# A change to a kernel

A Trainium2 kernel in Tile for eight cores. Each change is traced through the code before it is run; then its result is given, and at the end why.

## The inputs

From the reference program:

~~~python
D_MODEL = 1024
BATCH = 1
SEQ = 256
DEPTH = 1
MIX_WIDTH = D_MODEL
HEAD_DIM = 64
ATTN_WIDTH = MIX_WIDTH // 2
N_ATTN_HEADS = ATTN_WIDTH // HEAD_DIM
CONV_WIDTH = MIX_WIDTH - ATTN_WIDTH
CONV_GROUPS = 8
CONV_KERNEL = 31
MOBA_BLOCK = 256
MOBA_TOPK = 3
Q_CHUNK = 32
N_BUCKETS = 32
MAX_DISTANCE = 1024
FFN_HIDDEN = 2816
FFN_CONV = 3
EPS = 1e-6
NEG = -1e30
kernel_name = "hymba_moba_conformer_convffn_adaln"
_drawn_inputs = setup_float32
def setup_float32(seed: int = 0) -> dict:
    key = jax.random.key(0)
    ks = jax.random.split(key, 20)
    D, F = D_MODEL, FFN_HIDDEN
    n_in = 3 * ATTN_WIDTH + 2 * CONV_WIDTH
    nrm = jax.random.normal
    f32 = jnp.float32
    return {
        "x": nrm(ks[0], (BATCH, SEQ, D), f32),
        "c": nrm(ks[1], (BATCH, D), f32),
        "rel_bias": 0.5 * nrm(ks[2], (N_ATTN_HEADS, N_BUCKETS), f32),
        "ada_w": 0.5 * D ** -0.5 * nrm(ks[3], (DEPTH, D, 6 * D), f32),
        "ada_b": 0.02 * nrm(ks[4], (DEPTH, 6 * D), f32),
        "norm1_g": 1.0 + 0.05 * nrm(ks[5], (DEPTH, D), f32),
        "w_in": D ** -0.5 * nrm(ks[6], (DEPTH, D, n_in), f32),
        "q_norm_g": 1.0 + 0.05 * nrm(ks[7], (DEPTH, HEAD_DIM), f32),
        "k_norm_g": 1.0 + 0.05 * nrm(ks[8], (DEPTH, HEAD_DIM), f32),
        "conv_dw_w": CONV_KERNEL ** -0.5 * nrm(ks[9], (DEPTH, CONV_KERNEL, CONV_WIDTH), f32),
        "conv_dw_b": 0.02 * nrm(ks[10], (DEPTH, CONV_WIDTH), f32),
        "conv_norm_g": 1.0 + 0.05 * nrm(ks[11], (DEPTH, CONV_WIDTH), f32),
        "conv_norm_b": 0.02 * nrm(ks[12], (DEPTH, CONV_WIDTH), f32),
        "w_out": MIX_WIDTH ** -0.5 * nrm(ks[13], (DEPTH, MIX_WIDTH, D), f32),
        "norm2_g": 1.0 + 0.05 * nrm(ks[14], (DEPTH, D), f32),
        "w_up": D ** -0.5 * nrm(ks[15], (DEPTH, D, 2 * F), f32),
        "ffn_dw_w": FFN_CONV ** -0.5 * nrm(ks[16], (DEPTH, FFN_CONV, 2 * F), f32),
        "ffn_dw_b": 0.02 * nrm(ks[17], (DEPTH, 2 * F), f32),
        "w_down": F ** -0.5 * nrm(ks[18], (DEPTH, F, D), f32),
    }
def setup_float32(seed=0):
    import zlib
    import numpy as np
    out = dict(_drawn_inputs(seed))
    spreads = {}
    factors = {'rel_bias': 2.933,
     'ada_b': 2.775,
     'norm1_g': 6.585,
     'q_norm_g': 8.0,
     'k_norm_g': 8.0,
     'conv_dw_b': 8.0,
     'conv_norm_g': 7.189,
     'conv_norm_b': 29.733,
     'norm2_g': 3.757,
     'ffn_dw_b': 8.0}
    for name, (base, spread) in spreads.items():
        noise = np.random.default_rng([zlib.crc32(name.encode()), seed]).standard_normal(out[name].shape)
        drawn = base * np.exp(spread * noise) if base else spread * noise
        out[name] = __import__('jax').numpy.asarray(drawn.astype(out[name].dtype))
    for name, factor in factors.items():
        out[name] = (out[name] * factor).astype(out[name].dtype)
    return out
def setup_inputs():
    return {k: jnp.asarray(v).astype(jnp.bfloat16) for k, v in setup_float32(0).items()}
~~~

## The kernel

This version passes the check below.

~~~python
import numpy as np
import concourse.bass as bass
from concourse import mybir
AF = mybir.ActivationFunctionType
ALU = mybir.AluOpType
AX = mybir.AxisListType
BF = mybir.dt.bfloat16
FH = mybir.dt.float16
F32 = mybir.dt.float32
ALL8 = ("core_a", "core_b", "hbm")
BUCKET_STARTS = [0, 1, 2, 3, 4, 5, 6, 7, 8, 9, 10, 11, 12, 13, 14, 15, 16, 21, 27, 35, 46, 59, 77, 99, 128, 166, 216]
EPS = 1e-6
def input_shard_spec():
    return {
        "c": (None, ALL8),
        "rel_bias": (ALL8, None),
        "ada_w": (None, ALL8, None),
        "conv_dw_w": (None, None, ALL8),
        "conv_dw_b": (None, ALL8),
        "conv_norm_g": (None, ALL8),
        "conv_norm_b": (None, ALL8),
        "w_out": (None, None, ALL8),
        "w_down": (None, None, ALL8),
    }
def _onehot():
    import ml_dtypes
    oh = np.zeros((33, 384), np.float32)
    starts = np.array(BUCKET_STARTS)
    for j in range(384):
        d = j - 127
        oh[int(np.searchsorted(starts, d, side="right")) - 1 if d >= 0 else 32, j] = 1.0
    return oh.astype(ml_dtypes.bfloat16)
def _eye():
    import ml_dtypes
    return np.eye(128, dtype=np.float32).astype(ml_dtypes.bfloat16)
def kernel(tc, ins, outs):
    nc = tc.nc
    out = outs[0]
    V, S, G, T, SP = nc.vector, nc.scalar, nc.gpsimd, nc.tensor, nc.sync
    pid = SP.partition_id()
    pidt = G.partition_id()
    oh_dram = nc.inline_tensor(_onehot(), name="t5_onehot")
    rank_dram = nc.inline_tensor(np.repeat(np.eye(8, dtype=np.float32)[:, None, :], 128, axis=1), name="rank_onehot")
    eye_dram = nc.inline_tensor(_eye(), name="eye128")
    ET = mybir.EngineType
    with tc.sbuf_pool(name="sb", bufs=1) as sb, tc.psum_pool(name="ps", bufs=1) as pp, tc.tile_pool(name="dr", bufs=1, space=bass.MemoryType.DRAM) as dr:
        with tc.manual_schedule(engines={ET.PE, ET.Activation, ET.DVE, ET.Pool, ET.SP}):
            body(tc, ins, out, V, S, G, T, SP, pid, pidt, sb, pp, dr, oh_dram, rank_dram, eye_dram)
def body(tc, ins, out, V, S, G, T, SP, pid, pidt, sb, pp, dr, oh_dram, rank_dram, eye_dram):
    def st(shape, dt, name):
        return sb.tile(shape, dt, name=name)
    def mm(name):
        return pp.tile([128, 512], F32, name=name, tag="mm", bufs=6)
    def sm(name):
        return pp.tile([128, 512], F32, name=name, tag="sm", bufs=2)
    def after(inst, *earlier):
        for e in earlier:
            tc.add_manual_dep(inst.ins, e.ins.name, mybir.DependencyInfo(mybir.DependencyClass.Sync, mybir.DependencyReason.DATA), reason="order")
        return inst
    c_t = st([128, 1], BF, "c_t")
    ada = st([128, 6144], BF, "ada")
    x_t = st([128, 2, 1024], BF, "x_t")
    eyeb = st([128, 128], BF, "eyeb")
    win = st([128, 8, 5, 64], BF, "win")
    stg1 = st([56, 128], BF, "stg1")
    stgA = st([16, 128], BF, "stgA")
    stgB = st([128, 128], BF, "stgB")
    stg3 = st([128, 736], BF, "stg3")
    oh = st([33, 384], BF, "oh")
    relc = st([33, 1], BF, "relc")
    rk = st([128, 8], F32, "rk")
    wout = st([128, 8, 128], BF, "wout")
    wupf = st([128, 5664], BF, "wup")
    wup = wupf[:, 0:5632].rearrange("p (k j n) -> p k j n", k=8, j=2)
    wdn = st([128, 3, 8, 128], BF, "wdn")
    m1s = st([128, 16], F32, "m1s")
    m1r = st([128, 8, 16], F32, "m1r")
    m2s = st([128, 32], F32, "m2s")
    m2r = st([128, 8, 32], F32, "m2r")
    ys = st([128, 256], BF, "ys")
    yr = st([128, 8, 256], BF, "yr")
    zs = st([128, 256], BF, "zs")
    zr = st([128, 8, 256], BF, "zr")
    qs = st([128, 2], F32, "qs")
    qr = st([128, 8, 2], F32, "qr")
    PT = ((0, 128), (128, 128))
    hr = [[st([128, (8, 8, 6)[i], 128], BF, f"hr{a}{i}") for i in range(3)] for a in range(2)]
    fs = [st([128, 128], BF, f"fs{a}") for a in range(2)]
    fr = [st([128, 8, 128], BF, f"fr{a}") for a in range(2)]
    onef = st([128, 384], FH, "onef")
    V.memset(onef[:], 1.0)
    V.memset(relc[32:33, :], -1e30)
    V.memset(stgA[0:1, 0:64], 0.0)
    V.memset(stgB[:], 0.0)
    V.memset(stg3[:], 0.0)
    SP.dma_start(out=ada[:, 0:1024], in_=ins["ada_w"][0, :, 0:1024])
    S.dma_start(out=c_t[:], in_=ins["c"][0].rearrange("(p o) -> p o", o=1))
    SP.dma_start(out=x_t[:, 0, :], in_=ins["x"][0, 0:128, :])
    SP.dma_start(out=ada[:, 1024:2048], in_=ins["ada_w"][0, :, 1024:2048])
    S.preload_act_table_set("natural_log_exp_and_others")
    S.dma_start(out=stg1[0:48, :], in_=ins["ada_b"][0].rearrange("(r f) -> r f", f=128))
    S.dma_start(out=x_t[:, 1, 0:768], in_=ins["x"][0, 128:256, 0:768])
    SP.dma_start(out=x_t[:, 1, 768:1024], in_=ins["x"][0, 128:256, 768:1024])
    S.dma_start(out=eyeb[:], in_=eye_dram[:])
    wi = ins["w_in"][0].rearrange("(k p) (j n) -> p k j n", p=128, j=5)[:, :, :, bass.ds(pid * 64, 64)]
    SP.dma_start(out=win[:, :, 2, :], in_=wi[:, :, 1, :])
    G.dma_start(out=stg1[48:56, :], in_=ins["norm1_g"][0].rearrange("(r f) -> r f", f=128))
    G.dma_start(out=relc[0:32, :], in_=ins["rel_bias"][0].rearrange("(p o) -> p o", o=1))
    G.dma_start(out=stgA[0:1, 64:128], in_=ins["conv_dw_w"][0, 0:1, :])
    G.dma_start(out=stgA[1:16, :].rearrange("s (two c) -> s two c", two=2), in_=ins["conv_dw_w"][0, 1:31, :].rearrange("(s two) c -> s two c", two=2))
    G.dma_start(out=oh[:], in_=oh_dram[:])
    fpar = st([128, 6, 4], F32, "fpar")
    mhalf = st([128, 2], F32, "mhalf")
    G.memset(fpar[:], 0.0)
    G.memset(mhalf[:], -0.5)
    o64 = st([128, 128], BF, "o64")
    csq = st([128, 256], BF, "csq")
    qk = st([128, 2, 256], FH, "qk")
    keK = st([128, 256], BF, "keK")
    keQ = st([128, 256], BF, "keQ")
    cvb = st([128, 1], FH, "cvb")
    v_t = st([128, 2, 128], BF, "v_t")
    yn = st([128, 2, 128], BF, "yn")
    cw = st([128, 16, 128], FH, "cw")
    bd = st([128, 128], BF, "bd")
    oneb = st([128, 128], BF, "oneb")
    ok1 = st([128, 1], BF, "ok1")
    epst = st([128, 1], F32, "epst")
    ainp = st([128, 288], FH, "ainp")
    V.memset(epst[:], EPS)
    V.memset(oneb[:], 1.0)
    V.memset(o64[:], 1.0 / 64)
    V.memset(csq[0:64, :], 0.0)
    V.memset(qk[64:128, :, :], 0.0)
    V.memset(cvb[0:64, :], 0.0)
    V.memset(v_t[:, :, 64:128], 1.0)
    V.memset(yn[:, :, 64:128], 0.0)
    V.memset(cw[:, :, 0:64], 0.0)
    V.memset(ok1[:], 1.0 / 1024)
    V.memset(keK[64:128, :], 0.0)
    V.memset(keQ[0:64, :], 0.0)
    V.memset(ainp[:, 0:32], 0.0)
    G.memset(wupf[:, 5632:5664], 0.0)
    V.memset(bd[:], 0.0)
    V.memset(bd[0:64, 0:64], 1.0 / 64)
    V.memset(bd[64:128, 64:128], 1.0 / 64)
    def warm(n, w=256, p=None):
        p = mm("warm") if p is None else p
        for _ in range(n):
            T.matmul(p[:, 0:w], lhsT=onef[:, 0:128], rhs=onef[:, 0:w], start=True, stop=True)
    with tc.collective(
        replica_groups=[list(range(8))],
        shared_outs=[m1r[:], m2r[:], yr[:], zr[:], qr[:], *[t[:] for h in hr for t in h], *[t[:] for t in fr]],
        sems=20,
    ) as cc:
        sems = cc.sems
        def send(dst, src, i):
            n = cc.remote_dma_broadcast_einops(dst, src, remote_sem=sems[i], repeat="R p f -> S p R f")
            cc.wait_inc(sems[i], n, acquire=[dst])
        ce = st([128, 1], F32, "ce")
        cs = st([128, 1], FH, "cs")
        S.activation(ce[:], c_t[:], AF.Exp, scale=-1.0)
        V.tensor_scalar(out=ce[:], in0=ce[:], scalar1=1.0, scalar2=None, op0=ALU.add)
        V.reciprocal(ce[:], ce[:])
        V.tensor_tensor(out=cs[:], in0=c_t[:], in1=ce[:], op=ALU.mult)
        par = st([128, 56], F32, "par")
        hpA = st([128, 16], BF, "hpA")
        cenf = st([128, 128], FH, "cenf")
        cen = cenf[:, 64:128]
        G.memset(cenf[:, 0:64], 0.0)
        G.dma_start(out=stgB[0:1, 64:128], in_=ins["q_norm_g"][:])
        G.dma_start(out=stgB[1:2, 0:64], in_=ins["k_norm_g"][:])
        G.dma_start(out=stgB[2:3, 64:128], in_=ins["conv_dw_b"][:])
        G.dma_start(out=stgB[3:4, 64:128], in_=ins["conv_norm_g"][:])
        psm = sm("psm")
        warm(16)
        for i in range(16):
            if i == 8:
                warm(1)
            psml = T.matmul(psm[:, i:i + 1], lhsT=ada[:, i * 128:(i + 1) * 128], rhs=cs[:], start=True, stop=True)
        sq = st([128, 2, 512], BF, "sq")
        sv = st([128, 2, 512], BF, "sv")
        ss = st([128, 2, 3], F32, "ss")
        rxs = st([128, 3], F32, "rxs")
        rx = st([128, 2], F32, "rx")
        dgx = st([128, 2, 128], FH, "dgx")
        def sqa(a, lo, n, c):
            S.activation(sq[:, a, 0:n], x_t[:, a, lo:lo + n], AF.Square, accum_out=ss[:, 0, c:c + 1])
        def sqv(a, lo, n, c):
            return V.scalar_tensor_tensor(out=sv[:, a, 0:n], in0=x_t[:, a, lo:lo + n], scalar=1.0, in1=x_t[:, a, lo:lo + n], op0=ALU.mult, op1=ALU.mult, accum_out=ss[:, 1, c:c + 1])
        sqa(0, 0, 512, 0)
        sqv(0, 512, 512, 0)
        V.tensor_scalar(out=rxs[:, 0:1], in0=ss[:, 1, 0:1], scalar1=1024 * EPS, scalar2=None, op0=ALU.add)
        S.activation(rx[:, 0:1], ss[:, 0, 0:1], AF.Ln, bias=rxs[:, 0:1])
        S.activation(rx[:, 0:1], rx[:, 0:1], AF.Exp, scale=-0.5)
        m1 = V.tensor_copy(m1s[:], psm[:, 0:16])
        send(m1r[:], m1s[:], 0)
        G.dma_start(out=stgB[5:13, :], in_=ins["norm2_g"][0].rearrange("(r f) -> r f", f=128))
        G.dma_start(out=stgB[4:5, 64:128], in_=ins["conv_norm_b"][:])
        sqa(1, 0, 288, 1)
        sqv(1, 288, 480, 1)
        sqa(1, 768, 256, 2)
        V.scalar_tensor_tensor(out=rxs[:, 1:2], in0=ss[:, 0, 1:2], scalar=1024 * EPS, in1=ss[:, 1, 1:2], op0=ALU.add, op1=ALU.add)
        S.activation(rx[:, 1:2], ss[:, 0, 2:3], AF.Ln, bias=rxs[:, 1:2])
        S.activation(rx[:, 1:2], rx[:, 1:2], AF.Exp, scale=-0.5)
        after(SP.dma_start(out=win[:, :, 3, :], in_=wi[:, :, 4, :]), psml)
        SP.dma_start(out=win[:, :, 0, :], in_=wi[:, :, 3, :])
        SP.dma_start(out=win[:, 0:4, 1, :], in_=wi[:, 0:4, 0, :])
        SP.dma_start(out=win[:, 4:8, 1, :], in_=wi[:, 4:8, 0, :])
        SP.dma_start(out=rk[:], in_=rank_dram[bass.ds(pid, 1), :, :].rearrange("o p f -> p (o f)"))
        SP.dma_start(out=win[:, :, 4, :], in_=wi[:, :, 2, :])
        ps1 = sm("ps1")
        T.matmul(ps1[:, 64:80], lhsT=stgA[:], rhs=eyeb[0:16, 0:16], start=True, stop=True)
        T.matmul(ps1[:, 0:56], lhsT=stg1[:], rhs=eyeb[0:56, 0:56], start=True, stop=True)
        ps4 = mm("ps4")
        T.matmul(ps4[:, 0:384], lhsT=relc[:, 0:1].broadcast_to([33, 128]), rhs=oh[:], start=True, stop=True)
        warm(4)
        def mkdgx(a):
            V.tensor_scalar(out=dgx[:, a, :], in0=eyeb[:], scalar1=rx[:, a:a + 1], scalar2=32.0, op0=ALU.mult, op1=ALU.mult)
        mkdgx(0)
        V.tensor_copy(par[:], ps1[:, 0:56])
        mod = st([128, 48], F32, "mod")
        s1 = st([128, 8], F32, "s1")
        V.tensor_reduce(out=mod[:, 0:16], in_=m1r[:].rearrange("p r c -> p c r"), op=ALU.add, axis=AX.X)
        V.tensor_tensor(out=mod[:, 0:16], in0=mod[:, 0:16], in1=par[:, 0:16], op=ALU.add)
        V.scalar_tensor_tensor(out=s1[:], in0=mod[:, 8:16], scalar=1.0, in1=par[:, 48:56], op0=ALU.add, op1=ALU.mult)
        mkdgx(1)
        for h in range(2):
            V.tensor_scalar(out=cen[h * 64:(h + 1) * 64, :], in0=eyeb[h * 64:(h + 1) * 64, h * 64:(h + 1) * 64], scalar1=-1.0 / 64, scalar2=None, op0=ALU.add)
        V.tensor_copy(hpA[:], ps1[:, 64:80])
        tb = st([128, 384], BF, "tb")
        S.activation(tb[:], ps4[:, 0:384], AF.Copy)
        tdr = dr.tile([128 * 384], BF, name="tdr")
        SP.dma_start(out=tdr[:].rearrange("(p f) -> p f", f=384), in_=tb[:])
        G.tensor_tensor(out=cw[:, :, 64:128], in0=cen.rearrange("p (o b) -> p o b", o=1).broadcast_to([128, 16, 64]), in1=hpA[:].rearrange("p (a o) -> p a o", o=1).broadcast_to([128, 16, 64]), op=ALU.mult)
        xo = st([128, 2, 128], BF, "xo")
        G.tensor_copy(xo[:], x_t[:, :, bass.ds(pidt * 128, 128)])
        pst = [mm(f"pst{g}") for g in range(4)]
        KO = (2, 0, 3, 1, 6, 4, 7, 5)
        for a in range(2):
            for k in (2, 3, 0, 1, 6, 7, 4, 5):
                T.matmul(pst[k // 2][:, (k % 2) * 256 + a * 128:(k % 2) * 256 + (a + 1) * 128], lhsT=x_t[:, a, k * 128:(k + 1) * 128], rhs=dgx[:, a, :], start=True, stop=True)
        xn = st([128, 8, 256], FH, "xn")
        for k in KO:
            src = pst[k // 2][:, (k % 2) * 256:(k % 2 + 1) * 256]
            if k // 2 % 2 == 0:
                V.scalar_tensor_tensor(out=xn[:, k, :], in0=src, scalar=s1[:, k:k + 1], in1=mod[:, k:k + 1].broadcast_to([128, 256]), op0=ALU.mult, op1=ALU.add)
            else:
                S.activation(xn[:, k, :], src, AF.Identity, scale=s1[:, k:k + 1], bias=mod[:, k:k + 1])
        SP.dma_start(out=ada[:, 2048:3072], in_=ins["ada_w"][0, :, 2048:3072])
        SP.dma_start(out=ada[:, 3072:4096], in_=ins["ada_w"][0, :, 3072:4096])
        wo = ins["w_out"][0]
        SP.dma_start(out=wout[0:64, :, :].rearrange("p q n -> p (q n)"), in_=wo[0:512, :].rearrange("(p q) n -> p (q n)", q=8))
        SP.dma_start(out=wout[64:128, :, :].rearrange("p q n -> p (q n)"), in_=wo[512:1024, :].rearrange("(p q) n -> p (q n)", q=8))
        biasT = st([128, 256], BF, "biasT")
        SP.dma_start(out=biasT[:], in_=tdr[127:127 + 128 * 383].rearrange("(p f) -> p f", f=383)[:, 0:256])
        SP.dma_start(out=ada[:, 4096:6144], in_=ins["ada_w"][0, :, 4096:6144])
        SP.dma_start(out=stg3[0:3, 0:704].rearrange("k (j n) -> k j n", j=2), in_=ins["ffn_dw_w"][0].rearrange("k (j n) -> k j n", j=2)[:, :, bass.ds(pid * 352, 352)])
        SP.dma_start(out=stg3[3:4, 0:704].rearrange("k (j n) -> k j n", j=2), in_=ins["ffn_dw_b"][:].rearrange("k (j n) -> k j n", j=2)[:, :, bass.ds(pid * 352, 352)])
        wu = ins["w_up"][0].rearrange("(k p) (j n) -> p k j n", p=128, j=2)[:, :, :, bass.ds(pid * 352, 352)]
        SP.dma_start(out=wup[:, :, 1, :], in_=wu[:, :, 1, :])
        SP.dma_start(out=wup[:, 0:2, 0, :], in_=wu[:, 0:2, 0, :])
        psK, psQ = mm("psK"), mm("psQ")
        def proj(ps, lo, ks):
            for k in ks:
                T.matmul(ps[:, 0:256], lhsT=win[:, k, lo:lo + 2, :].rearrange("p a b -> p (a b)"), rhs=xn[:, k, :], start=(k == KO[0]), stop=(k == KO[7]))
        rke = st([128, 256], F32, "rke")
        e1 = st([64, 256], F32, "e1")
        H0, H1 = slice(0, 128), slice(128, 256)
        psS, psT = mm("psS"), mm("psT")
        psC = [mm("psC0"), mm("psC1")]
        hpB = st([128, 13], F32, "hpB")
        ps2 = sm("ps2")
        pm = sm("pm")
        gq = st([128, 1], F32, "gq")
        cbb = st([128, 1], F32, "cbb")
        MI = (128, 128, 96)
        proj(psK, 2, KO[0:4])
        proj(psQ, 0, KO[0:2])
        proj(psK, 2, KO[4:6])
        proj(psQ, 0, KO[2:4])
        proj(psK, 2, KO[6:8])
        proj(psQ, 0, KO[4:6])
        T.matmul(ps2[:, 0:13], lhsT=stgB[:], rhs=eyeb[:, 0:13], start=True, stop=True)
        V.tensor_copy(hpB[:], ps2[:, 0:13])
        S.activation(e1[:], psK[64:128, 0:256], AF.Exp, scale=-1.0)
        S.activation(keK[0:64, :], psK[0:64, 0:256], AF.Square)
        for h in (H0, H1):
            V.tensor_scalar(out=e1[:, h], in0=e1[:, h], scalar1=1e30, scalar2=1.0, op0=ALU.min, op1=ALU.add)
        V.tensor_scalar(out=gq[64:128, :], in0=hpB[64:128, 0:1], scalar1=0.125, scalar2=None, op0=ALU.mult)
        V.tensor_copy(cvb[64:128, :], hpB[64:128, 2:3])
        proj(psQ, 0, KO[6:8])
        T.matmul(pm[:, 0:256], lhsT=bd[:], rhs=keK[:], start=True, stop=False)
        S.activation(keQ[64:128, :], psQ[64:128, 0:256], AF.Square)
        S.activation(e1[:, H0], e1[:, H0], AF.Ln)
        S.activation(e1[:, H0], e1[:, H0], AF.Exp, scale=-1.0)
        V.reciprocal(e1[:, H1], e1[:, H1])
        for a in range(2):
            for k in range(8):
                T.matmul(psC[1][:, 128 + a * 64:128 + (a + 1) * 64], lhsT=xn[:, k, a * 128:(a + 1) * 128], rhs=win[:, k, 4, :], start=(k == 0), stop=(k == 7))
            if a == 0:
                T.matmul(pm[:, 0:256], lhsT=bd[:], rhs=keQ[:], start=False, stop=True)
        def mod2(js):
            for i in js:
                d = 32 + (i if i < 8 else i + 16 if i < 16 else i - 8)
                T.matmul(ps2[:, d:d + 1], lhsT=ada[:, 2048 + i * 128:2048 + (i + 1) * 128], rhs=cs[:], start=True, stop=True)
        S.activation(rke[:], pm[:, 0:256], AF.Ln, bias=epst[:])
        S.activation(rke[:], rke[:], AF.Exp, scale=-0.5)
        S.activation(v_t[:, :, 0:64], psC[1][:, 128:256].rearrange("p (a b) -> p a b", a=2), AF.Copy)
        def gated(t):
            V.tensor_tensor(out=ainp[64:128, 30 + t:158 + t], in0=psQ[0:64, t:t + 128], in1=e1[:, t:t + 128], op=ALU.mult)
            V.tensor_tensor(out=ainp[0:64, 31 + t:159 + t], in0=psQ[0:64, t:t + 128], in1=e1[:, t:t + 128], op=ALU.mult)
        mod2(range(16))
        gated(0)
        V.scalar_tensor_tensor(out=qk[0:64, 0, :], in0=psK[0:64, 0:256], scalar=hpB[0:64, 1:2], in1=rke[0:64, :], op0=ALU.mult, op1=ALU.mult)
        V.scalar_tensor_tensor(out=qk[0:64, 1, :], in0=psQ[64:128, 0:256], scalar=gq[64:128, :], in1=rke[64:128, :], op0=ALU.mult, op1=ALU.mult)
        gated(128)
        def conv(h, js):
            for j in js:
                T.matmul(psC[h][:, 0:128], lhsT=cw[:, j, :], rhs=ainp[:, 2 * j + h * 128:2 * j + h * 128 + 128], start=(j == 0), stop=(j == 15))
        conv(0, range(8))
        T.matmul(psS[:, 0:128], lhsT=biasT[:, 0:128], rhs=eyeb[:], start=True, stop=False)
        T.matmul(psS[:, 128:256], lhsT=biasT[:, 128:256], rhs=eyeb[:], start=False, stop=False)
        T.matmul(psS[:, 256:384], lhsT=biasT[:, 0:128], rhs=eyeb[:], start=False, stop=False)
        T.matmul(psT[:, 0:256], lhsT=eyeb[:], rhs=biasT[:, 0:256], start=True, stop=False)
        T.matmul(psT[:, 256:384], lhsT=eyeb[:], rhs=biasT[:, 0:128], start=False, stop=False)
        T.matmul(ps2[:, 16:17], lhsT=cenf[:], rhs=cvb[:], start=True, stop=True)
        V.tensor_copy(cbb[64:128, :], ps2[64:128, 16:17])
        conv(0, range(8, 11))
        T.matmul(psS[:, 0:128], lhsT=qk[:, 1, 0:128], rhs=qk[:, 0, 0:128], start=False, stop=False)
        T.matmul(psS[:, 128:384], lhsT=qk[:, 1, 128:256], rhs=qk[:, 0, :], start=False, stop=True)
        T.matmul(psT[:, 0:256], lhsT=qk[:, 0, 0:128], rhs=qk[:, 1, :], start=False, stop=False)
        T.matmul(psT[:, 256:384], lhsT=qk[:, 0, 128:256], rhs=qk[:, 1, 128:256], start=False, stop=False)
        conv(0, range(11, 16))
        conv(1, range(8))
        for j in range(2):
            for i in range(3):
                T.matmul(ps2[:, 64 + (j * 3 + i) * 4:64 + (j * 3 + i + 1) * 4], lhsT=stg3[:, j * 352 + i * 128:j * 352 + (i + 1) * 128], rhs=eyeb[:, 0:4], start=True, stop=True)
        mod2(range(16, 24))
        nm = st([128, 2], F32, "nm")
        dn = st([128, 2, 128], BF, "dn")
        cz = st([128, 256], F32, "cz")
        zc = st([128, 256], F32, "zc")
        pv = sm("pv")
        pT = st([128, 384], BF, "pT")
        rv = st([128, 2], F32, "rv")
        rvh = st([128, 2], FH, "rvh")
        V.tensor_reduce(out=nm[:, 0:1], in_=psS[:, 0:128], op=ALU.max, axis=AX.X, negate=True)
        S.activation(dn[:, 0, :], eyeb[:], AF.Copy, scale=nm[:, 0:1])
        V.tensor_reduce(out=nm[:, 1:2], in_=psS[:, 128:384], op=ALU.max, axis=AX.X, negate=True)
        V.tensor_scalar(out=dn[:, 1, :], in0=eyeb[:], scalar1=nm[:, 1:2], scalar2=None, op0=ALU.mult)
        S.activation(csq[64:128, H0], psC[0][64:128, 0:128], AF.Square, bias=cbb[64:128, :])
        T.matmul(psT[:, 0:256], lhsT=oneb[:], rhs=dn[:].rearrange("p a b -> p (a b)"), start=False, stop=False)
        T.matmul(psT[:, 256:384], lhsT=oneb[:], rhs=dn[:, 1, :], start=False, stop=True)
        mod2(range(24, 32))
        T.matmul(pv[:, 0:1], lhsT=csq[:, H0], rhs=o64[:, 0:1], start=True, stop=True)
        conv(1, range(8, 16))
        pte = S.activation(pT[:], psT[:, 0:384], AF.Exp)
        S.preload_act_table_set("silu_and_others")
        gjunk = st([128, 4, 8], F32, "gjunk")
        gpar = st([128, 4], F32, "gpar")
        for c, (src, lo, add) in enumerate(((par, 16, 0.0), (par, 32, 1.0), (par, 40, 0.0), (hpB, 5, 0.0))):
            gj = V.scalar_tensor_tensor(out=gjunk[:, c, :], in0=src[:, lo:lo + 8], scalar=add, in1=rk[:], op0=ALU.add, op1=ALU.mult, accum_out=gpar[:, c:c + 1])
        zci = V.tensor_scalar(out=zc[64:128, H0], in0=psC[0][64:128, 0:128], scalar1=cbb[64:128, :], scalar2=None, op0=ALU.add)
        def rvar(h, src):
            V.tensor_scalar(out=rv[:, h:h + 1], in0=src, scalar1=EPS, scalar2=None, op0=ALU.add)
            G.tensor_tensor(out=rvh[:, h:h + 1], in0=rv[:, h:h + 1], in1=mhalf[:, 0:1], op=ALU.pow)
        rvar(0, pv[:, 0:1])
        m2c = V.tensor_copy(m2s[:], ps2[:, 32:64])
        send(m2r[:], m2s[:], 3)
        after(SP.dma_start(out=wup[:, 2:6, 0, :], in_=wu[:, 2:6, 0, :]), zci)
        SP.dma_start(out=wup[:, 6:7, 0, :], in_=wu[:, 6:7, 0, :])
        def rmul(h):
            T.matmul(pv[:, 128 + h * 128:256 + h * 128], lhsT=rvh[:, h:h + 1].broadcast_to([128, 128]), rhs=eyeb[:], start=True, stop=True)
        for i in range(3):
            V.tensor_copy(fpar[0:MI[i], i:6:3, :], ps2[0:MI[i], 64:88].rearrange("p (j c) -> p j c", c=4)[:, i:6:3, :])
        fdg = st([128, 6, 3, 128], BF, "fdg")
        def mkfdg(j):
            G.tensor_tensor(out=fdg[:, j, :, :], in0=eyeb[:].rearrange("p (o b) -> p o b", o=1).broadcast_to([128, 3, 128]), in1=fpar[:, j, 0:3].rearrange("p (a o) -> p a o", o=1).broadcast_to([128, 3, 128]), op=ALU.mult)
        V.tensor_scalar(out=zc[64:128, H1], in0=psC[1][64:128, 0:128], scalar1=cbb[64:128, :], scalar2=None, op0=ALU.add)
        G.tensor_tensor(out=csq[64:128, H1], in0=zc[64:128, H1], in1=zc[64:128, H1], op=ALU.mult)
        psY, psL = mm("psY"), mm("psL")
        T.matmul(psY[:, 0:65], lhsT=pT[:, 0:128], rhs=v_t[:, 0, 0:65], start=True, stop=True)
        T.matmul(psY[:, 65:130], lhsT=pT[:, 128:256], rhs=v_t[:, 0, 0:65], start=True, stop=False)
        T.matmul(psY[:, 65:130], lhsT=pT[:, 256:384], rhs=v_t[:, 1, 0:65], start=False, stop=True)
        rmul(0)
        warm(2)
        rl = st([128, 2], F32, "rl")
        V.reciprocal(rl[:], psY[:, 0:130].rearrange("p (a c) -> p a c", a=2)[:, :, 64])
        psx = mm("psx")
        V.tensor_tensor(out=yn[:, :, 0:64], in0=psY[:, 0:130].rearrange("p (a c) -> p a c", a=2)[:, :, 0:64], in1=rl[:].rearrange("p (a o) -> p a o", o=1).broadcast_to([128, 2, 64]), op=ALU.mult)
        V.tensor_tensor(out=cz[64:128, H0], in0=pv[64:128, 128:256], in1=zc[64:128, H0], op=ALU.mult)
        msh = st([128, 8], F32, "msh")
        sh2 = st([128, 8], FH, "sh2")
        for a in range(2):
            T.matmul(psL[:, a * 128:(a + 1) * 128], lhsT=yn[:, a, :], rhs=eyeb[:], start=True, stop=True)
        T.matmul(psx[:, 256:257], lhsT=csq[:, H1], rhs=o64[:, 0:1], start=True, stop=True)
        rvar(1, psx[:, 256:257])
        for a in range(2):
            T.matmul(psx[:, a * 128:(a + 1) * 128], lhsT=xo[:, a, :], rhs=eyeb[:], start=True, stop=True)
        psB = sm("psB")
        nB = st([128, 6], F32, "nB")
        G.memset(nB[:], 0.0)
        def shift(j, ks=range(8)):
            for k in ks:
                for i in (range(3) if k < 7 else (2, 1, 0)):
                    m = MI[i]
                    T.matmul(psB[0:m, j * 3 + i:j * 3 + i + 1], lhsT=wup[:, k, j, i * 128:i * 128 + m], rhs=sh2[:, k:k + 1], start=(k == 0 and i == 0), stop=(k == 7 and i == 0))
        warm(3)
        rmul(1)
        def ysend(half, lo, n, i):
            rows = slice(half * 64, half * 64 + 64)
            k = cc.remote_dma_broadcast_einops(yr[rows, :, lo:lo + n], ys[rows, lo:lo + n], remote_sem=sems[i], repeat="R (p q) f -> S (R p) q f", sizes={"q": 8})
            cc.wait_inc(sems[i], k, acquire=[yr[rows, :, lo:lo + n]])
        silu0 = S.activation(ys[64:128, 0:96], cz[64:128, 0:96], AF.Silu, scale=hpB[64:128, 3:4], bias=hpB[64:128, 4:5])
        ysend(1, 0, 96, 2)
        xoT = st([128, 256], F32, "xoT")
        S.activation(xoT[:], psx[:, 0:256], AF.Copy)
        gown = st([128, 3], F32, "gown")
        gacc = st([128, 3], F32, "gacc")
        gs = st([128, 1], F32, "gs")
        def pick(c):
            V.scalar_tensor_tensor(out=gjunk[:, c, :], in0=mod[:, 16 + c * 8:24 + c * 8], scalar=1.0, in1=rk[:], op0=ALU.mult, op1=ALU.mult, accum_out=gacc[:, c:c + 1])
        V.tensor_reduce(out=msh[:], in_=m2r[:, :, 24:32].rearrange("p r c -> p c r"), op=ALU.add, axis=AX.X)
        ysc = V.tensor_copy(ys[0:64, :], psL[0:64, 0:256])
        after(SP.dma_start(out=wup[:, 7:8, 0, :], in_=wu[:, 7:8, 0, :]), ysc)
        V.tensor_tensor(out=sh2[:], in0=msh[:], in1=par[:, 24:32], op=ALU.add)
        V.tensor_reduce(out=mod[:, 16:40], in_=m2r[:, :, 0:24].rearrange("p r c -> p c r"), op=ALU.add, axis=AX.X)
        ysend(0, 0, 96, 1)
        ysend(0, 96, 160, 18)
        pick(0)
        pick(1)
        czi = V.tensor_tensor(out=cz[64:128, H1], in0=pv[64:128, 256:384], in1=zc[64:128, H1], op=ALU.mult)
        V.scalar_tensor_tensor(out=gown[:, 1:2], in0=gacc[:, 1:2], scalar=gpar[:, 1:2], in1=gpar[:, 3:4], op0=ALU.add, op1=ALU.mult)
        V.tensor_tensor(out=gown[:, 0:1], in0=gacc[:, 0:1], in1=gpar[:, 0:1], op=ALU.add)
        pick(2)
        V.tensor_tensor(out=gs[:], in0=gown[:, 0:1], in1=gown[:, 1:2], op=ALU.mult)
        V.tensor_tensor(out=gown[:, 2:3], in0=gacc[:, 2:3], in1=gpar[:, 2:3], op=ALU.add)
        shift(1)
        shift(0, range(2))
        for lo, n, i in ((96, 96, 14), (192, 64, 19)):
            sil = S.activation(ys[64:128, lo:lo + n], cz[64:128, lo:lo + n], AF.Silu, scale=hpB[64:128, 3:4], bias=hpB[64:128, 4:5])
            ysend(1, lo, n, i)
        mkfdg(4)
        xs = st([128, 256], F32, "xs")
        V.tensor_scalar(out=xs[:, 0:64], in0=psx[:, 0:64], scalar1=gown[:, 1:2], scalar2=None, op0=ALU.mult)
        S.activation(xs[:, 64:256], psx[:, 64:256], AF.Copy, scale=gown[:, 1:2])
        dg2 = st([128, 128], FH, "dg2")
        g2r = st([128, 128], F32, "g2r")
        x2T = st([128, 2, 128], FH, "x2T")
        def zsend(lo, n, i):
            send(zr[:, :, lo:lo + n], zs[:, lo:lo + n], i)
        OC = ((0, 64), (64, 32), (96, 96), (192, 64))
        psO = [None] * 4
        x2f = st([128, 256], F32, "x2f")
        for c, (lo, n) in enumerate(OC):
            psO[c] = mm(f"psO{c}")
            for r in range(8):
                T.matmul(psO[c][:, 0:n], lhsT=wout[:, r, :], rhs=yr[:, r, lo:lo + n], start=(r == 0), stop=(r == 7))
            if c == 1:
                shift(0, range(2, 8))
                V.scalar_tensor_tensor(out=zs[:, 0:64], in0=psO[0][:, 0:64], scalar=gs[:], in1=xs[:, 0:64], op0=ALU.mult, op1=ALU.add)
                zsend(0, 64, 4)
                V.tensor_scalar(out=dg2[:], in0=eyeb[:], scalar1=gown[:, 2:3], scalar2=None, op0=ALU.mult)
        def zstep(c, lo, n):
            o = lo - OC[c][0]
            V.scalar_tensor_tensor(out=zs[:, lo:lo + n], in0=psO[c][:, o:o + n], scalar=gs[:], in1=xs[:, lo:lo + n], op0=ALU.mult, op1=ALU.add)
        def xstep(c):
            lo, n = OC[c]
            V.scalar_tensor_tensor(out=x2f[:, lo:lo + n], in0=psO[c][:, 0:n], scalar=gown[:, 0:1], in1=xoT[:, lo:lo + n], op0=ALU.mult, op1=ALU.add)
        mkfdg(5)
        mkfdg(3)
        zstep(1, 64, 32)
        for c in range(4):
            xstep(c)
        zstep(2, 96, 32)
        zsend(64, 64, 10)
        zstep(2, 128, 64)
        zstep(3, 192, 64)
        x2h = st([128, 256], FH, "x2h")
        sq2 = st([128, 256], BF, "sq2")
        for lo, n in ((0, 192), (192, 64)):
            S.activation(sq2[:, lo:lo + n], x2f[:, lo:lo + n], AF.Square)
        pg = mm("pg")
        T.matmul(pg[:, 0:128], lhsT=onef[:, 0:128], rhs=dg2[:], start=True, stop=True)
        S.activation(g2r[:], pg[:, 0:128], AF.Copy)
        rbc = st([128, 256], F32, "rbc")
        hid = [[st([128, PT[a][1]], BF, f"hid{a}{i}") for i in range(3)] for a in range(2)]
        sg = [[st([128, PT[a][1]], BF, f"sg{a}{i}") for i in range(3)] for a in range(2)]
        psU, pd = {}, {}
        G3, U3 = [(1, i) for i in range(3)], [(0, i) for i in range(3)]
        order = [U3[0], G3[0], U3[1], G3[1], U3[2], G3[2]]
        ut = [[st([128, PT[a][1]], F32, f"ut{a}{i}") for i in range(6)] for a in range(2)]
        uw = [[st([128, 2, PT[a][1]], F32, f"uw{a}{i}") for i in range(6)] for a in range(2)]
        def pu(a, j, i):
            if (a, i) not in psU:
                psU[a, i] = mm(f"pu{a}{i}")
            return psU[a, i][:, j * 128:(j + 1) * 128]
        def up(a, j, i, lo=None, n=None, ks=range(8)):
            if lo is None:
                lo, n = (PT[a], (64, 64))[a == 0]
            o = lo - PT[a][0]
            p = pu(a, j, i)
            for k in ks:
                w0 = k * 704 + j * 352 + i * 128
                T.matmul(p[:, o:o + n], lhsT=wupf[:, w0:w0 + 128], rhs=zr[:, k, lo:lo + n], start=(k == 0), stop=(k == 7))
        def scale2(a, i):
            m = MI[i]
            lo, n = PT[a]
            V.tensor_tensor(out=hb[0:m, i:6:3, 2 + lo:2 + lo + n], in0=psU[a, i][0:m, 0:256].rearrange("p (j n) -> p j n", j=2), in1=rbc[0:m, lo:lo + n].rearrange("p (o n) -> p o n", o=1).broadcast_to([m, 2, n]), op=ALU.mult)
        def scale(a, j, i):
            m, jj = MI[i], j * 3 + i
            lo, n = PT[a]
            V.tensor_tensor(out=hb[0:m, jj, 2 + lo:2 + lo + n], in0=pu(a, j, i)[0:m, 0:n], in1=rbc[0:m, lo:lo + n], op=ALU.mult)
        pcs = {}
        def conv(a, j, i):
            m, jj = MI[i], j * 3 + i
            lo, n = PT[a]
            pc = pcs[a, j, i] = (mm, sm)[j](f"pc{a}{jj}")
            for k in range(3):
                T.matmul(pc[:, 0:n], lhsT=fdg[0:m, jj, k, :], rhs=hb[0:m, jj, k + lo:k + lo + n], start=(k == 0), stop=(k == 2))
        def silu(a, i):
            m, jj = MI[i], 3 + i
            src = pcs[a, 1, i][0:m, 0:PT[a][1]] if (a, 1, i) in pcs else ut[a][jj][0:m, :]
            S.activation(sg[a][i][0:m, :], src, AF.Silu, bias=bp[0:m, jj:jj + 1])
        def fuse(a, i):
            m = MI[i]
            V.scalar_tensor_tensor(out=hid[a][i][0:m, :], in0=pcs[a, 0, i][0:m, 0:PT[a][1]], scalar=bp[0:m, i:i + 1], in1=sg[a][i][0:m, :], op0=ALU.add, op1=ALU.mult)
        def tap(a, i, k):
            m = MI[i % 3]
            lo, n = PT[a]
            dst = ut[a][i][0:m, :] if k == 2 else uw[a][i][0:m, k, :]
            S.activation(dst, hb[0:m, i, k + lo:k + lo + n], AF.Identity, scale=fpar[0:m, i, k:k + 1], **({"bias": bp[0:m, i:i + 1]} if k == 2 and i < 3 else {}))
        def stt(a, i, k):
            m = MI[i % 3]
            lo, n = PT[a]
            t = ut[a][i][0:m, :]
            V.scalar_tensor_tensor(out=t, in0=hb[0:m, i, k + lo:k + lo + n], scalar=fpar[0:m, i, k:k + 1], in1=t, op0=ALU.mult, op1=ALU.add)
        def ptap(a, i, k):
            m = MI[i % 3]
            lo, n = PT[a]
            G.tensor_scalar(out=uw[a][i][0:m, k, :], in0=hb[0:m, i, k + lo:k + lo + n], scalar1=fpar[0:m, i, k:k + 1], scalar2=None, op0=ALU.mult)
        def tadd(a, i, k):
            m = MI[i % 3]
            V.tensor_tensor(out=ut[a][i][0:m, :], in0=ut[a][i][0:m, :], in1=uw[a][i][0:m, k, :], op=ALU.add)
        def tsum(a, i, k):
            m = MI[i % 3]
            G.tensor_tensor(out=ut[a][i][0:m, :], in0=ut[a][i][0:m, :], in1=uw[a][i][0:m, k, :], op=ALU.add)
        def gate(a, i):
            m = MI[i]
            V.tensor_tensor(out=hid[a][i][0:m, :], in0=ut[a][i][0:m, :], in1=sg[a][i][0:m, :], op=ALU.mult)
        def ship(a, i):
            s = (6, 7, 8, 9, 11, 12)[a * 3 + i]
            n = cc.remote_dma_broadcast_einops(hr[a][i][:], hid[a][i][0:MI[i], :], remote_sem=sems[s], repeat="R (p q) f -> S (R p) q f", sizes={"p": 16})
            cc.wait_inc(sems[s], n, acquire=[hr[a][i][:]])
        dn_seen = [0, 0]
        def down(a, i, lo=0, hi=8):
            rs = range(lo, min(hi, (8, 8, 6)[i]))
            parts = ((0, 128),) if a == 0 else ((0, 64), (64, 64))
            for c, n in parts:
                if (a, c) not in pd:
                    pd[a, c] = mm(f"pd{a}{c}")
                for x, r in enumerate(rs):
                    T.matmul(pd[a, c][:, 0:n], lhsT=hr[a][i][:, r, :], rhs=wdn[:, i, r, c:c + n], start=(dn_seen[a] + x == 0), stop=(dn_seen[a] + x == 21))
            dn_seen[a] += len(rs)
        for j, i in order[:3]:
            up(0, j, i, 0, 64)
        psr = sm("psr")
        for a in range(2):
            T.matmul(psr[:, a:a + 1], lhsT=sq2[:, a * 128:(a + 1) * 128], rhs=ok1[:], start=True, stop=True)
        for j, i in order[3:]:
            up(0, j, i, 0, 64)
        qsl = V.tensor_scalar(out=qs[:], in0=psr[:, 0:2], scalar1=EPS / 8, scalar2=None, op0=ALU.add)
        send(qr[:], qs[:], 5)
        zsend(128, 128, 13)
        mkfdg(2)
        V.tensor_copy(x2h[:], x2f[:])
        for i in range(3):
            q = (8, 8, 6)[i]
            ld = SP.dma_start(out=wdn[:, i, 0:q, :].rearrange("p q n -> p (q n)"), in_=ins["w_down"][0].rearrange("(r h) n -> r h n", h=352)[:, i * 128:i * 128 + q * 16, :].rearrange("r (p q) n -> r p (q n)", q=q))
            if i == 0:
                after(ld, qsl)
        for i in range(3):
            V.tensor_scalar(out=nB[0:MI[i], i:6:3], in0=psB[0:MI[i], i:6:3], scalar1=-1.0, scalar2=None, op0=ALU.mult)
        hb = st([128, 6, 258], BF, "hb")
        for h in range(2):
            V.tensor_copy(hb[:, :, h], nB[:])
        wsum = st([128, 6], F32, "wsum")
        bp = st([128, 6], F32, "bp")
        V.tensor_reduce(out=wsum[:], in_=fpar[:, :, 0:3], op=ALU.add, axis=AX.X)
        r2 = st([128, 2], F32, "r2")
        r2r = V.tensor_reduce(out=r2[:], in_=qr[:].rearrange("p r c -> p c r"), op=ALU.add, axis=AX.X)
        V.tensor_tensor(out=bp[:], in0=wsum[:], in1=nB[:], op=ALU.mult)
        V.tensor_tensor(out=bp[:], in0=fpar[:, :, 3], in1=bp[:], op=ALU.subtract)
        r2h = st([128, 2], FH, "r2h")
        for a in range(2):
            G.tensor_tensor(out=r2h[:, a:a + 1], in0=r2[:, a:a + 1], in1=mhalf[:, a:a + 1], op=ALU.pow)
        for j, i in order[2:4] + order[:2]:
            up(0, j, i, 64, 64)
        pq = [sm("pq0"), sm("pq1")]
        def bcast(a):
            T.matmul(pq[a][:, 0:128], lhsT=r2h[:, a:a + 1].broadcast_to([128, 128]), rhs=eyeb[:], start=True, stop=True)
            S.activation(rbc[:, a * 128:(a + 1) * 128], pq[a][:, 0:128], AF.Copy)
        def resid():
            px = pcs["px"] = sm("px")
            for a in range(2):
                T.matmul(px[:, a * 128:(a + 1) * 128], lhsT=x2h[:, a * 128:(a + 1) * 128], rhs=eyeb[:], start=True, stop=True)
        def resid2():
            S.activation(x2T[:], pcs["px"][:, 0:256].rearrange("p (a b) -> p a b", a=2), AF.Copy)
        bcast(0)
        plan = (
            (up, 1, 1, 0), (scale2, 0, 1), (scale2, 0, 0), (bcast, 1), (tap, 0, 1, 2), (up, 1, 0, 0),
            (tap, 0, 0, 1), (conv, 0, 1, 1), (tap, 0, 0, 2), (scale, 1, 1, 0), (stt, 0, 1, 1), (scale, 1, 0, 0),
            (ptap, 0, 0, 0), (up, 0, 1, 2), (silu, 0, 1), (tsum, 0, 0, 1), (stt, 0, 1, 0), (up, 0, 0, 2),
            (tsum, 0, 0, 0), (conv, 0, 1, 0), (tap, 1, 0, 2), (scale2, 0, 2), (silu, 0, 0), (up, 1, 1, 1),
            (gate, 0, 1), (conv, 1, 1, 0), (up, 1, 0, 1), (silu, 1, 0), (conv, 0, 1, 2), (silu, 0, 2),
            (stt, 1, 0, 1), (gate, 0, 0), (stt, 1, 0, 0), (conv, 0, 0, 2), (scale, 1, 0, 1), (gate, 1, 0),
            (fuse, 0, 2), (up, 1, 0, 2), (scale, 1, 1, 1), (ship, 0, 1), (up, 1, 1, 2), (tap, 1, 1, 2),
            (stt, 1, 1, 1), (conv, 1, 1, 1), (down, 0, 1, 0, 4), (down, 0, 1, 4, 8), (silu, 1, 1), (scale, 1, 1, 2),
            (stt, 1, 1, 0), (ship, 0, 0), (scale, 1, 0, 2), (ship, 0, 2), (gate, 1, 1), (conv, 1, 1, 2),
            (resid,), (conv, 1, 0, 2), (down, 0, 2, 3, 6), (down, 0, 0, 0, 4), (silu, 1, 2), (ship, 1, 0),
            (down, 0, 0, 4, 8), (down, 0, 2, 0, 3), (down, 1, 0, 4, 8), (down, 1, 0, 0, 4), (ship, 1, 1), (down, 1, 1, 4, 8),
            (fuse, 1, 2), (ship, 1, 2), (resid2,), (down, 1, 1, 0, 4), (down, 1, 2, 0, 8),
        )
        for f, *args in plan:
            f(*args)
        fm = [st([128, 128], FH, f"fm{a}") for a in range(2)]
        def fmul(a, c, n):
            V.tensor_tensor(out=fm[a][:, c:c + n], in0=pd[a, c][:, 0:n], in1=g2r[:, c:c + n], op=ALU.mult)
        def fadd(a, c, n, i):
            r = V.tensor_tensor(out=fs[a][:, c:c + n], in0=fm[a][:, c:c + n], in1=x2T[:, a, c:c + n], op=ALU.add)
            send(fr[a][:, :, c:c + n], fs[a][:, c:c + n], i)
            return r
        fmul(0, 0, 128)
        fadd(0, 0, 128, 15)
        fmul(1, 0, 64)
        fadd(1, 0, 64, 16)
        fmul(1, 64, 64)
        last = fadd(1, 64, 64, 17)
        for a in range(2):
            after(SP.dma_start(out=out[0, a * 128:(a + 1) * 128, :], in_=fr[a][:].rearrange("p r f -> p (r f)")), last)
~~~

## The check

Each version is built for the chip and then run in the instruction-level simulator with its race detector on. The run must end, and the outputs must be finite and agree with the reference within bounds. A version can fail by a data race, a semaphore race, a deadlock, NaN or inf, wrong values, a read of memory that it has not written, or a refusal by the build. The simulator fills memory that was never written with NaN and refuses most reads of bytes that still belong to an earlier tile. Tile gives a tile its slot at its first write; tiles of one tag take their slots in the order in which the code first writes them, while other ready work may be reordered; a deadlock over slots is found when the kernel is built.

## Change 1, to the kernel above

~~~diff
--- before.py
+++ after.py
@@ -378,23 +378,25 @@
         def mkfdg(j):
             G.tensor_tensor(out=fdg[:, j, :, :], in0=eyeb[:].rearrange("p (o b) -> p o b", o=1).broadcast_to([128, 3, 128]), in1=fpar[:, j, 0:3].rearrange("p (a o) -> p a o", o=1).broadcast_to([128, 3, 128]), op=ALU.mult)
         V.tensor_scalar(out=zc[64:128, H1], in0=psC[1][64:128, 0:128], scalar1=cbb[64:128, :], scalar2=None, op0=ALU.add)
-        G.tensor_tensor(out=csq[64:128, H1], in0=zc[64:128, H1], in1=zc[64:128, H1], op=ALU.mult)
         psY, psL = mm("psY"), mm("psL")
         T.matmul(psY[:, 0:65], lhsT=pT[:, 0:128], rhs=v_t[:, 0, 0:65], start=True, stop=True)
         T.matmul(psY[:, 65:130], lhsT=pT[:, 128:256], rhs=v_t[:, 0, 0:65], start=True, stop=False)
         T.matmul(psY[:, 65:130], lhsT=pT[:, 256:384], rhs=v_t[:, 1, 0:65], start=False, stop=True)
+        warm(2)
         rmul(0)
         warm(2)
         rl = st([128, 2], F32, "rl")
         V.reciprocal(rl[:], psY[:, 0:130].rearrange("p (a c) -> p a c", a=2)[:, :, 64])
         psx = mm("psx")
+        V.tensor_tensor(out=csq[64:128, H1], in0=zc[64:128, H1], in1=zc[64:128, H1], op=ALU.mult)
         V.tensor_tensor(out=yn[:, :, 0:64], in0=psY[:, 0:130].rearrange("p (a c) -> p a c", a=2)[:, :, 0:64], in1=rl[:].rearrange("p (a o) -> p a o", o=1).broadcast_to([128, 2, 64]), op=ALU.mult)
         V.tensor_tensor(out=cz[64:128, H0], in0=pv[64:128, 128:256], in1=zc[64:128, H0], op=ALU.mult)
         msh = st([128, 8], F32, "msh")
         sh2 = st([128, 8], FH, "sh2")
+        T.matmul(psx[:, 256:257], lhsT=csq[:, H1], rhs=o64[:, 0:1], start=True, stop=True)
+        warm(1)
         for a in range(2):
             T.matmul(psL[:, a * 128:(a + 1) * 128], lhsT=yn[:, a, :], rhs=eyeb[:], start=True, stop=True)
-        T.matmul(psx[:, 256:257], lhsT=csq[:, H1], rhs=o64[:, 0:1], start=True, stop=True)
         rvar(1, psx[:, 256:257])
         for a in range(2):
             T.matmul(psx[:, a * 128:(a + 1) * 128], lhsT=xo[:, a, :], rhs=eyeb[:], start=True, stop=True)
@@ -406,8 +408,6 @@
                 for i in (range(3) if k < 7 else (2, 1, 0)):
                     m = MI[i]
                     T.matmul(psB[0:m, j * 3 + i:j * 3 + i + 1], lhsT=wup[:, k, j, i * 128:i * 128 + m], rhs=sh2[:, k:k + 1], start=(k == 0 and i == 0), stop=(k == 7 and i == 0))
-        warm(3)
-        rmul(1)
         def ysend(half, lo, n, i):
             rows = slice(half * 64, half * 64 + 64)
             k = cc.remote_dma_broadcast_einops(yr[rows, :, lo:lo + n], ys[rows, lo:lo + n], remote_sem=sems[i], repeat="R (p q) f -> S (R p) q f", sizes={"q": 8})
@@ -422,9 +422,8 @@
         def pick(c):
             V.scalar_tensor_tensor(out=gjunk[:, c, :], in0=mod[:, 16 + c * 8:24 + c * 8], scalar=1.0, in1=rk[:], op0=ALU.mult, op1=ALU.mult, accum_out=gacc[:, c:c + 1])
         V.tensor_reduce(out=msh[:], in_=m2r[:, :, 24:32].rearrange("p r c -> p c r"), op=ALU.add, axis=AX.X)
+        V.tensor_tensor(out=sh2[:], in0=msh[:], in1=par[:, 24:32], op=ALU.add)
         ysc = V.tensor_copy(ys[0:64, :], psL[0:64, 0:256])
-        after(SP.dma_start(out=wup[:, 7:8, 0, :], in_=wu[:, 7:8, 0, :]), ysc)
-        V.tensor_tensor(out=sh2[:], in0=msh[:], in1=par[:, 24:32], op=ALU.add)
         V.tensor_reduce(out=mod[:, 16:40], in_=m2r[:, :, 0:24].rearrange("p r c -> p c r"), op=ALU.add, axis=AX.X)
         ysend(0, 0, 96, 1)
         ysend(0, 96, 160, 18)
@@ -436,11 +435,15 @@
         pick(2)
         V.tensor_tensor(out=gs[:], in0=gown[:, 0:1], in1=gown[:, 1:2], op=ALU.mult)
         V.tensor_tensor(out=gown[:, 2:3], in0=gacc[:, 2:3], in1=gpar[:, 2:3], op=ALU.add)
-        shift(1)
+        shift(1, range(4))
+        rmul(1)
+        shift(1, range(4, 8))
         shift(0, range(2))
         for lo, n, i in ((96, 96, 14), (192, 64, 19)):
             sil = S.activation(ys[64:128, lo:lo + n], cz[64:128, lo:lo + n], AF.Silu, scale=hpB[64:128, 3:4], bias=hpB[64:128, 4:5])
             ysend(1, lo, n, i)
+            if lo == 96:
+                after(SP.dma_start(out=wup[:, 7:8, 0, :], in_=wu[:, 7:8, 0, :]), sil)
         mkfdg(4)
         xs = st([128, 256], F32, "xs")
         V.tensor_scalar(out=xs[:, 0:64], in0=psx[:, 0:64], scalar1=gown[:, 1:2], scalar2=None, op0=ALU.mult)
@@ -458,7 +461,7 @@
             for r in range(8):
                 T.matmul(psO[c][:, 0:n], lhsT=wout[:, r, :], rhs=yr[:, r, lo:lo + n], start=(r == 0), stop=(r == 7))
             if c == 1:
-                shift(0, range(2, 8))
+                shift(0, range(2, 7))
                 V.scalar_tensor_tensor(out=zs[:, 0:64], in0=psO[0][:, 0:64], scalar=gs[:], in1=xs[:, 0:64], op0=ALU.mult, op1=ALU.add)
                 zsend(0, 64, 4)
                 V.tensor_scalar(out=dg2[:], in0=eyeb[:], scalar1=gown[:, 2:3], scalar2=None, op0=ALU.mult)
@@ -484,6 +487,7 @@
         pg = mm("pg")
         T.matmul(pg[:, 0:128], lhsT=onef[:, 0:128], rhs=dg2[:], start=True, stop=True)
         S.activation(g2r[:], pg[:, 0:128], AF.Copy)
+        shift(0, range(7, 8))
         rbc = st([128, 256], F32, "rbc")
         hid = [[st([128, PT[a][1]], BF, f"hid{a}{i}") for i in range(3)] for a in range(2)]
         sg = [[st([128, PT[a][1]], BF, f"sg{a}{i}") for i in range(3)] for a in range(2)]
~~~

### Trace

1. The diff, hunk by hunk.
 - The square into `csq[64:128, H1]` leaves G and becomes a V instruction after the `rl` reciprocal.
 - `warm(2)` is added before `rmul(0)`: one more tile of tag `mm` (6 buffers).
 - The matmul into `psx[:, 256:257]` moves ahead of the two `psL` matmuls, with `warm(1)` between: one more `mm` tile, and `psx` is now first written before `psL`.
 - `warm(3)` and `rmul(1)` go from before the `ysend` definition: one `mm` tile fewer there, and the write of `pv[:, 256:384]` moves.
 - `sh2` is computed before `ysc`. The load of `wup[:, 7:8, 0, :]` leaves its place behind `ysc`.
 - `shift(1)` splits into k 0..3 and k 4..7, with `rmul(1)` between (tag `sm`: `psB`, `pv`).
 - The `wup` load is now issued after the `sil` with `lo == 96`.
 - `shift(0, range(2, 8))` becomes `range(2, 7)`, and `shift(0, range(7, 8))` follows the `g2r` activation.

2. The square on V. The operands are `zc` twice (F32, SBUF, partitions 64..127) and the output is `csq` (BF, the same partitions). Both inputs start in the same quadrant, so the Vector engine's different-quadrant hang condition does not arise. `zc[64:128, H1]` is written earlier on V by `V.tensor_scalar(out=zc[64:128, H1], ...)`. The Trainium skill warns that the DRAIN alone does not make a same-engine read-after-write safe. Tile records this pair from the two access patterns and supplies the semaphore; the manual schedule fixes order, and the printed code adds manual edges only through `after`. Rows 0..63 of `csq` were zeroed by `V.memset(csq[0:64, :], 0.0)`. The matmul reads all 128 rows of H1, all written. Closed.

3. Can V and PE block each other here? V order: `zc` H1, `rl` (waits for `psY`), `csq` H1, `yn`, `cz` H0 (waits for `rmul(0)`), `rvar(1)` (waits for `psx` column 256). PE order: `psY`, warm, `rmul(0)`, warm, `psx` 256 (waits for `csq`), warm, `psL` (waits for `yn`), `psx` 0:256. `csq` and `yn` need only `psY` and `zc`; `rmul(0)` needs `rvh[:, 0:1]`, whose source `rvar(0)` is earlier on V and whose G power no longer has the square queued behind it. No edge runs backwards.

4. The `mm` slots. First writes now run: `psK`, `psQ`, `psC1`, `psC0`, `psS`, `psT`, `psY`, warmA, warmB, `psx`, warmC, `psL`, `psO0`..`psO3`, `pg`, `pu00`. Taking strict rotation by six as the hardest case:
 - `psY` follows `psK` (last read by `qk[0:64, 0, :]`), and warmA follows `psQ` (last read in `gated(128)`); both are before the convolutions' results on V.
 - warmB follows `psC1`: last read by the `zc` H1 add on V. Before it V needs `ps2` columns and `pv` column 0, all earlier on PE.
 - `psx` follows `psC0`: read by the Square on S and by `zci`. The earlier S work does not need `psx`.
 - warmC follows `psS` (two `nm` reductions); `psL` follows `psT` (`pte`).
 No slot waits for something after it.

5. Onward in the same rotation: `psO0` follows `psY` (readers `rl`, `yn`), `psO1` warmA, `psO2` warmB, and `psO3` follows `psx`. Is `psx` released before PE needs `psO3`? Its readers are `rvar(1)`, `xoT` and the two `xs` instructions. These need `gown[:, 1:2]`, which comes from `gacc` and `gpar`, and S reaches `xs` after the two `sil`. Those need `czi`, which needs `rmul(1)`, ahead of every `psO` on PE. Closed. `pg` follows warmC. `pu00` follows `psL`, read by `ysc`. `pu01` and `pu02` follow `psO0` and `psO1`, whose last readers `xstep(0)` and `xstep(1)` precede on V anything needing `pu`. The sequence from `psO0` on keeps its former order.

6. `psx` written in the new order. The 256 column carries `start=True` and is a single matmul; later matmuls into 0:128 and 128:256 also start. The Trainium skill says on PSUM that `first_mm` clears bits, not data, over the bank, so column 256 keeps its value for `rvar(1)`. That read against the later PE writes in one bank is a two-engine pair within one tensor, which Tile serializes. No bank conflict.

7. `rmul(1)` inside `shift(1)`. Question: does V stand in front of itself? `czi` reads `pv[64:128, 256:384]` and so waits for `rmul(1)`, which on PE stands behind `shift(1, range(4))`. That needs `sh2`, and `sh2` needs `msh` from `m2r`. On V the order is `msh`, `sh2`, `ysc`, `mod[:, 16:40]`, `pick(0)`, `pick(1)`, `czi`: `sh2` is ahead. `m2r` needs every core's `send(m2r[:], m2s[:], 3)`, which each issues before this point with nothing from `shift`. `rvh[:, 1:2]` comes from `rvar(1)`, also ahead of `czi`. `wup[:, :, 1, :]` is loaded with no condition. It closes.

8. Does `rmul(1)` spoil an open accumulation? `psB` has its j=1 group open in columns 3..5 after k=3. `rmul(1)` has `start=True`, but it clears bits in its own bank, `pv`. Both tiles are of tag `sm` with two buffers and are live together, so they lie in two banks. `psB` needs the slot of `ps2`, released by `m2c` and the three `fpar` copies, earlier on V.

9. `shift` indices by hand. j=1: k=0, i=0 starts at column 3 with m=128, clearing all four quadrants; i=1 (m=128) and i=2 (m=96) find clear bits and overwrite; k=4 adds; k=7 runs i = 2, 1, 0 and stops at i=0. Then j=0, k=0, i=0 starts at column 0 and clears the bank, but j=1 is finished and its data stays. k=0, i=1 and i=2 overwrite; k=1 comes before the loop over `OC`; k = 2..6 in it; k=7 once after `pg`. The union is 0..7, each once, with stop at the last. No other start touches that bank in between: `pg` is an `mm` tile.

10. Reader and slot successor of `psB`. `nB` is computed from `psB[0:MI[i], i:6:3]` after the `qsl` lines, later than the k=7 matmuls in code, so it depends on them. `psr` is first written after `shift(0, range(7, 8))` on PE and takes the slot of `pv`, whose last reader is `czi`. `pq0` takes the slot of `psr`, released by `qsl`, which V reaches before `r2`; `bcast(0)` needs `r2h` anyway.

11. The `wup` load of k=7. `after(SP.dma_start(out=wup[:, 7:8, 0, :], ...), sil)` uses the S instruction of `lo == 96`, bound just above. It waits for `czi`, then `rmul(1)`; neither reads `wup[:, 7, 0]`. Its readers, `shift(0, range(7, 8))` and `up`, come later and get the dependency from the tile's history. Does any earlier PE instruction read these bytes? `shift(0, range(2, 7))` ends at k=6, whose rows come from the loads `2:6` and `6:7`. `shift(1, ...)` at k=7 reads j=1 columns only. So no read precedes the write. Those readers do not wait for the next printed SP loads, `wdn`.

12. Semaphores. No `send`, `ysend`, `zsend` or index is altered; each of the indices 0..19 is still used once. `ysend(1, 96, 96, 14)` still follows its `sil`. Which engine issues the remote DMA is not printed, but the new local wait of the `wup` load rests on no later send. `ys` parts in flight stay disjoint from parts still being written.

13. Correctness of values: `sh2`, `zs`, `nB` and `bp` have the same formulas. The square is the same fp32 product rounded to BF.

14. Weighing: no fault is found. The riskiest new access is the k=7 read of `wup[:, 7, 0]` with its load delayed behind `sil`. It closes with `shift(0, range(2, 7))` and the final `shift(0, range(7, 8))` after the load in code. The next riskiest is `czi` waiting for `rmul(1)` behind `shift(1, range(4))`, closed by `sh2` standing ahead of `czi` on V. The forecast is a pass.

Verdict before the run: it passes the check (chance of passing: 90 in 100).

### Result

The version read memory that it had not written, or went out of bounds.

~~~text
concourse.bass_interp.WorkerFailure: Worker process crashed during simulation: 2 (exit code 1), 3 (exit code 1), 4 (exit code 1), 5 (exit code 1), 7 (exit code 1), 8 (exit code 1)
Worker 2 raised RuntimeError: Attempt to read data for psum tensor pv_485 (id: 19) accessed memory that's uninitialized
(The other workers' errors are in this exception's `raised`, and on stderr.)
~~~

## Trying a fix

The message says that on worker 2 psum tensor `pv_485` (id 19) was read before it was written; it names no columns, and the other workers' errors are not printed. `pv` gets column 0 from the `csq` matmul, 128:256 from `rmul(0)` and 256:384 from `rmul(1)`. The change moved `rmul(1)` behind `shift(1, range(4))`, which stands in the code after `czi`, the reader of `pv[64:128, 256:384]`. Tile records dependencies in code order, so `czi` got none on the later `rmul(1)`; step 7 took a wait for granted. The repair must put the write before the read in code. Raising `shift(1, range(4))` and `rmul(1)` to just above `czi` does that and leaves the changed order of every single engine alone, whereas lowering `czi` would reorder V. The other moved pairs, `csq`, `sh2`, `psx` and `wup` k=7, are written before they are read.

~~~diff
--- before.py
+++ after.py
@@ -430,4 +430,6 @@
         pick(0)
         pick(1)
+        shift(1, range(4))
+        rmul(1)
         czi = V.tensor_tensor(out=cz[64:128, H1], in0=pv[64:128, 256:384], in1=zc[64:128, H1], op=ALU.mult)
         V.scalar_tensor_tensor(out=gown[:, 1:2], in0=gacc[:, 1:2], scalar=gpar[:, 1:2], in1=gpar[:, 3:4], op0=ALU.add, op1=ALU.mult)
@@ -436,6 +438,4 @@
         V.tensor_tensor(out=gs[:], in0=gown[:, 0:1], in1=gown[:, 1:2], op=ALU.mult)
         V.tensor_tensor(out=gown[:, 2:3], in0=gacc[:, 2:3], in1=gpar[:, 2:3], op=ALU.add)
-        shift(1, range(4))
-        rmul(1)
         shift(1, range(4, 8))
         shift(0, range(2))
~~~

`czi` now follows the write of all its `pv` columns and waits for it. That wait is new: PE needs `sh2` for `shift(1, range(4))` and `rvh[:, 1:2]` for `rmul(1)`, and the V instructions behind both stand ahead of `czi`. `psB` takes the slot of `ps2`, whose readers are earlier, and `pv` keeps its own until `czi`. No count or space changes. A second fault hidden by the early crash is the remaining risk, chiefly around the delayed `wup` load. A pass is likely. Chance of passing: 90 in 100.

The patched version passed the check.

The pass confirms that writing `pv[:, 256:384]` ahead of `czi` in the code closes the fault and that no second fault lay behind it under this check. The patched version was not run on a chip. This cures the fault: the only order it adds is the wait that `czi` needs, and it gives up no part of the change. Placing `czi` below `rmul(1)` should serve as well, though no run tested it.

## Why change 1 failed

Tile makes a read wait only for writes traced before it. A write traced later is ordered the other way, as a write after a read, so V was bound to read these columns before PE filled them. `czi` is the only printed read of them. Before the change `rmul(1)` stood after `warm(3)`, ahead of `czi`, and that place protected the read.

A chip would be harmed too: PSUM keeps old data, so `czi` would multiply `zc` by stale values and feed wrong activations to `ys` (not run).

The trace in hindsight. Step 7 went wrong. It says `czi` "reads `pv[64:128, 256:384]` and so waits for `rmul(1)`, which on PE stands behind `shift(1, range(4))`". It assumed that a read waits for whichever instruction fills the bytes, and tested only for a cycle between V and PE. It never compared the two places in the code. The second hunk removed `rmul(1)` ahead of `ysend`, and the fourth put it after `gown[:, 2:3]`, while the kernel shows `czi` above that, just after `pick(1)`. Asking who writes the columns before the first read would have shown it.

The error carried on: step 5 closes `psO3` through `czi`, "which needs `rmul(1)`", step 11 has the `wup` load wait for `czi`, "then `rmul(1)`", and step 14 names that wait as closed by `sh2`. Step 10 calls `czi` the last reader of `pv`, which is right, but leaves out that in the failing version the last access was the `rmul(1)` write. Step 11's finding on the `wup` reads stands, and in the patched version the waits that steps 5, 7 and 11 relied on do exist.

To carry over. When a change moves a producer call such as `rmul(1)` later, find every read that must take its data from any of the columns it writes and check that each still comes after it in the code, since Tile makes a read wait only for writes traced before it.
